# A change to a kernel

A Trainium2 kernel in raw Bass. Each change is traced through the code before it is run; then its result is given, and at the end why.

## The inputs

From the reference program:

~~~python
D_MODEL = 1024
BATCH = 1
SEQ = 2048
DEPTH = 1
HEAD_DIM = 64
N_Q_HEADS = 16
N_KV_HEADS = 4
GROUP = N_Q_HEADS // N_KV_HEADS
ATTN_WIDTH = N_Q_HEADS * HEAD_DIM
KV_WIDTH = N_KV_HEADS * HEAD_DIM
WINDOW = 128
BLOCK = 128
ROT_DIM = HEAD_DIM // 4
ROPE_THETA = 500000.0
NEG_INF = -1e30
LRU_WIDTH = 1024
LRU_BLOCKS = 16
LRU_BLOCK_W = LRU_WIDTH // LRU_BLOCKS
CONV_W = 4
LRU_C = 8.0
MIX_WIDTH = ATTN_WIDTH + LRU_WIDTH
IN_DIM = ATTN_WIDTH + 2 * KV_WIDTH + ATTN_WIDTH + 2 * LRU_WIDTH
SPLITS = tuple(np.cumsum([ATTN_WIDTH, KV_WIDTH, KV_WIDTH, ATTN_WIDTH, LRU_WIDTH]).tolist())
EPS = 1e-6
kernel_name = "hymba_swa_sink_rglru_hybrid"
_drawn_inputs = setup_inputs
def setup_inputs(seed: int = 0) -> dict:
    key = jax.random.key(seed)
    ks = jax.random.split(key, 16)
    f32 = jnp.float32
    x = jax.random.normal(ks[0], (BATCH, SEQ, D_MODEL), f32)
    ln_gain = 1.0 + 0.02 * jax.random.normal(ks[1], (DEPTH, D_MODEL), f32)
    w_in = jax.random.normal(ks[2], (DEPTH, D_MODEL, IN_DIM), f32) * D_MODEL ** -0.5
    sinks = 0.5 * jax.random.normal(ks[3], (DEPTH, N_Q_HEADS), f32)
    conv_w = jax.random.normal(ks[4], (DEPTH, CONV_W, LRU_WIDTH), f32) * CONV_W ** -0.5
    conv_b = 0.02 * jax.random.normal(ks[5], (DEPTH, LRU_WIDTH), f32)
    w_rgate = jax.random.normal(ks[6], (DEPTH, LRU_BLOCKS, LRU_BLOCK_W, LRU_BLOCK_W), f32) * LRU_BLOCK_W ** -0.5
    b_rgate = 0.02 * jax.random.normal(ks[7], (DEPTH, LRU_WIDTH), f32)
    w_igate = jax.random.normal(ks[8], (DEPTH, LRU_BLOCKS, LRU_BLOCK_W, LRU_BLOCK_W), f32) * LRU_BLOCK_W ** -0.5
    b_igate = 0.02 * jax.random.normal(ks[9], (DEPTH, LRU_WIDTH), f32)
    a0 = jax.random.uniform(ks[10], (DEPTH, LRU_WIDTH), f32, 0.9, 0.999)
    sig = a0 ** (1.0 / LRU_C)
    lru_lambda = jnp.log(sig) - jnp.log1p(-sig)
    attn_out_gain = 1.0 + 0.02 * jax.random.normal(ks[11], (DEPTH, ATTN_WIDTH), f32)
    lru_out_gain = 1.0 + 0.02 * jax.random.normal(ks[12], (DEPTH, LRU_WIDTH), f32)
    w_out = jax.random.normal(ks[13], (DEPTH, MIX_WIDTH, D_MODEL), f32) * MIX_WIDTH ** -0.5
    final_gain = 1.0 + 0.02 * jax.random.normal(ks[14], (D_MODEL,), f32)
    return {"x": x, "ln_gain": ln_gain, "w_in": w_in, "sinks": sinks,
            "conv_w": conv_w, "conv_b": conv_b, "w_rgate": w_rgate, "b_rgate": b_rgate,
            "w_igate": w_igate, "b_igate": b_igate, "lru_lambda": lru_lambda,
            "attn_out_gain": attn_out_gain, "lru_out_gain": lru_out_gain,
            "w_out": w_out, "final_gain": final_gain}
def setup_inputs(seed=0):
    import zlib
    import numpy as np
    out = dict(_drawn_inputs(seed))
    spreads = {}
    factors = {'sinks': 8.0,
     'b_rgate': 8.0,
     'b_igate': 8.0,
     'attn_out_gain': 5.649,
     'lru_out_gain': 5.897,
     'final_gain': 2.871}
    for name, (base, spread) in spreads.items():
        noise = np.random.default_rng([zlib.crc32(name.encode()), seed]).standard_normal(out[name].shape)
        drawn = base * np.exp(spread * noise) if base else spread * noise
        out[name] = __import__('jax').numpy.asarray(drawn.astype(out[name].dtype))
    for name, factor in factors.items():
        out[name] = (out[name] * factor).astype(out[name].dtype)
    return out
~~~

## The kernel

This version passes the check below. Parts that the changes do not touch are left out, as marked.

~~~python
from contextlib import ExitStack
import numpy as np
import concourse.bass as bass
from concourse import mybir
F32 = mybir.dt.float32
F32R = mybir.dt.float32r
BF16 = mybir.dt.bfloat16
U8 = mybir.dt.uint8
ALU = mybir.AluOpType
ACT = mybir.ActivationFunctionType
AXX = mybir.AxisListType.X
P = 128
SEQ, D = 2048, 1024
KC = D // P
HD = 64
KV, GQ = 4, 4
BLK = 128
ROT = HD // 4
T = 512
NBLK = T // BLK
NQUART = SEQ // T
NITER = NQUART * KV
LRU_W = 1024
UNITS = LRU_W // P // KV
BW = 64
EPS = 1e-6
# ... lines 27 to 32 stand in the diff
COL_Q, COL_K, COL_V = 0, 1024, 1024 + KV * HD
COL_GA = COL_V + KV * HD
# ... lines 35 to 38 left out
WSLOTS = 3
# ... lines 40 to 49 left out
class Signal:
    def __init__(self, ctx, nc, name, per, unit=1, lead=1, ahead=0):
        self.sem = ctx.enter_context(nc.semaphore(name))
        self.name, self.per, self.unit, self.lead, self.count = name, per, unit, lead, 0
        self.prime = (lead * per - ahead) * unit
        self.ahead = ahead
    def at(self, n, k):
        return self.sem, n * (self.per * self.unit) + (self.lead * self.per + k) * self.unit
    def one(self):
        self.count += 1
        return self.sem, self.unit
    def checked(self, bodies, beyond=0):
        assert self.count == bodies * self.per + self.ahead + beyond, (self.name, self.count, self.per)
def hymba_kernel(nc, x, ln_gain, w_in, sinks, conv_w, conv_b, w_rgate, b_rgate, w_igate, b_igate,
# ... lines 64 to 77 stand in the diff
            return ctx.enter_context(nc.sbuf_tensor(name, shape, dt))
        def sem(name):
            return ctx.enter_context(nc.semaphore(name))
        def signal(name, per, unit=1, ahead=0):
            s = Signal(ctx, nc, name, per, unit, lead=2, ahead=ahead)
            signals.append(s)
# ... lines 84 to 96 stand in the diff
        cap = sb("cap", [P, 2, BLK])
        sink_all = sb("sink_all", [P, KV * GQ])
# ... lines 99 to 105 left out
        k_carry, o_low = kc_ol[0:HD], kc_ol[HD:]
# ... lines 107 to 110 left out
        v_carry = sb("v_carry", [P, KV, HD])
# ... lines 112 to 119 left out
        p_hi_c = sb("p_hi_c", [P, GQ, BLK], F32R)
        p_lo_c = sb("p_lo_c", [P, GQ, BLK], F32R)
# ... lines 122 to 135 stand in the diff
        gw_raw = sb("gw_raw", [P, UNITS, 2, P])
        gw_hi = sb("gw_hi", [P, UNITS, 2, P], F32R)
        gw_lo = sb("gw_lo", [P, UNITS, 2, P], F32R)
        ring = ctx.enter_context(nc.psum_tensor("ring", [P, RING, T], F32))
        ps_s = ctx.enter_context(nc.psum_tensor("ps_s", [P, GQ, 2 * BLK], F32))
        ps_t = ctx.enter_context(nc.psum_tensor("ps_t", [P, GQ, BLK], F32))
        ps_v = ctx.enter_context(nc.psum_tensor("ps_v", [P, GQ, BLK], F32))
        primed = sem("primed")
        consts_in = sem("consts_in")
        zeroed = sem("zeroed")
# ... lines 146 to 151 left out
        pro = [pro_x_in, pro_sq, pro_ms, pro_root, pro_rs, pro_norm, pro_T, pro_hi, pro_lo]
        table_in = sem("table_in")
        settled = sem("settled")
        w_in_dma = [signal(f"w_in_dma{s}", 4 if s == 0 else 3, 16, ahead=2 if s == 0 else 1)
                    for s in range(WSLOTS)]
# ... lines 157 to 162 left out
        x_in = signal("x_in", 1, 16)
        x_sq = signal("x_sq", 1)
        x_ms = signal("x_ms", 1)
        x_root = signal("x_root", 1)
        x_rs = signal("x_rs", 1)
        x_norm = signal("x_norm", 1)
# ... lines 169 to 196 left out
        p_low = signal("p_low", NBLK)
# ... lines 198 to 202 left out
        ya_done = signal("ya_done", NBLK)
        ya_out = signal("ya_out", 1, 16)
        sq_made = signal("sq_made", 4)
        sq_added = signal("sq_added", 4)
        xl_prev = signal("xl_prev", UNITS)
        xl_in = signal("xl_in", UNITS)
        u_conv = signal("u_conv", 3 * UNITS)
        xl_kept = signal("xl_kept", UNITS)
# ... lines 211 to 216 left out
        one_minus = signal("one_minus", UNITS)
# ... lines 218 to 220 left out
        scanned = signal("scanned", UNITS)
        h_kept = signal("h_kept", UNITS)
# ... lines 223 to 229 stand in the diff
        def bank_free(n, r):
            before = (r - RING) % NR
            late = 0 if r >= RING else 1
# ... lines 233 to 239 stand in the diff
                        quarter_start(qp, par)
                    eng.sem_inc(settled, 1)
                    with eng.Fori(0, KV - 1) as g:
# ... lines 243 to 252 stand in the diff
            chan = lambda v: v.rearrange("o (u p) -> p (o u)", p=P)
            sp.dma_start(ident[:, :], identity).then_inc(consts_in, 16)
            sp.dma_start(gain_row[:, :], ln_gain.broadcast_to([P, D])).then_inc(consts_in, 16)
            sp.dma_start(sink_all[:, :], sinks.broadcast_to([P, KV * GQ])).then_inc(consts_in, 16)
            with nc.allow_non_contiguous_dma(reason="per-channel parameters, a few KB once"):
                for i in range(CONV):
                    sp.dma_start(prm[:, :, C_W0 + i], conv_w[0, i:i + 1, :].rearrange(
# ... lines 260 to 268 stand in the diff
                             w_in[0, :, bass.ds(col, P)].rearrange("(k p) c -> p k c", p=P)
                             ).then_inc(*w_in_dma[i % WSLOTS].one())
            def load_next(n, g):
                sp.wait_ge(*w_low.at(n, KVG + 1 - WSLOTS))
# ... lines 273 to 308 left out
                load_next(n, following)
# ... lines 310 to 338 stand in the diff
                pool.wait_ge(*i_x.at(n, u + 1))
                nc.gpsimd.tensor_tensor(ri[u][:, :], ri[u][:, :], hs[u][:, :], ALU.mult
# ... lines 341 to 354 left out
            def sine_q(n, j):
                pool.wait_ge(*q_turn.at(n, 2 * j + 2))
                nc.gpsimd.tensor_tensor(swp[:, :], swp[:, :], sinT[:, :], ALU.mult
                                        ).then_inc(*q_sin.one())
# ... lines 359 to 398 stand in the diff
                m, i = (n, i) if i < NG else (n + 1, i - NG)
                s = i % WSLOTS
                act.wait_ge(*w_in_dma[s].at(m, W_DMA_AT[i]))
# ... lines 402 to 411 left out
            def square_x(n, xin, xsq, free):
                act.wait_ge(*xin)
                act.wait_ge(*free)
                nc.scalar.activation(a2[:, :].bitcast(BF16), xb[:, :], ACT.Square, accum_out=xs[:, 0:1]
                                     ).then_inc(*xsq.one())
# ... lines 417 to 477 left out
            def body(n, g, par, qp, following, nxt_par):
# ... lines 479 to 507 left out
                def lru_in(u):
# ... lines 509 to 517 stand in the diff
                                         ).then_inc(*ring_act.one())
                def high_u(u):
                    act.wait_ge(*u_conv.at(n, 3 * u + 3))
                    act.wait_ge(*ring_ready.at(n, R_I0 + 1 if u else R_I1 + 1 - NR))
# ... lines 522 to 529 stand in the diff
                    act.wait_ge(*ring_ready.at(n, (R_R0, R_R1)[u] + 1))
                    act.wait_ge(*scanned.at(n, u + 1 - UNITS))
                    act.sem_inc(settled, 1)
                    nc.scalar.activation(ra[u][:, :], bank((R_R0, R_R1)[u]), ACT.Tanh, scale=0.5,
                                         bias=prm[:, G, C_BR:C_BR + 1]).then_inc(*ring_act.one())
# ... lines 535 to 547 left out
                    act.sem_inc(settled, 1)
                    nc.scalar.activation(ri[u][:, :], bank((R_I0, R_I1)[u]), ACT.Tanh, scale=0.5,
                                         bias=prm[:, G, C_BI:C_BI + 1]).then_inc(*ring_act.one())
# ... lines 551 to 558 stand in the diff
                act.wait_ge(*ring_ready.at(n, R_I1 + 1 - NR))
                nc.scalar.activation(gw_hi[:, :, :, :], gw_raw[:, :, :, :], ACT.Copy).then_inc(*gw_high.one())
# ... lines 561 to 572 stand in the diff
                root_x(n, x_ms.at(n, 1), x_root)
# ... lines 574 to 622 left out
        def _(dve):
# ... lines 624 to 637 left out
# ... lines 638 to 644 stand in the diff
# ... lines 645 to 659 left out
            def stat_x(sq_in, xms):
                dve.wait_ge(*sq_in)
                nc.vector.tensor_scalar(xs[:, 1:2], xs[:, 0:1], 1.0 / D, EPS, ALU.mult, ALU.add
                                        ).then_inc(*xms.one())
# ... lines 664 to 763 left out
            def body(n, g, par, qp, following, nxt_par):
# ... lines 765 to 807 left out
                def gather_o(b):
# ... lines 809 to 817 left out
                    y = ya[:, :, b * BLK:(b + 1) * BLK]
# ... lines 819 to 827 stand in the diff
                    for i in range(3):
# ... lines 829 to 838 stand in the diff
                    nc.vector.tensor_tensor(u_lo[:, :], cu[u][:, :], f(u_hi[:, :]), ALU.subtract
# ... lines 840 to 846 stand in the diff
                    stt(out=hs[u][:, :], in0=a2[:, :], scalar=1.0, in1=hs[u][:, :], op0=ALU.add,
                        op1=ALU.mult).then_inc(*one_minus.one())
# ... lines 849 to 851 left out
                def lru_scan(u):
                    G = g * UNITS + u
                    dve.wait_ge(*scan_in.at(n, u + 1))
                    dve.wait_ge(*h_kept.at(n, u))
                    dve.wait_ge(*one_minus.at(n, u + 1))
                    nc.vector.tensor_tensor_scan(hs[u][:, :], ra[u][:, :], ri[u][:, :], h_carry[:, G, :],
                                                 ALU.mult, ALU.add).then_inc(*scanned.one())
# ... lines 859 to 865 stand in the diff
                nc.vector.tensor_tensor(gw_lo[:, :, :, :], gw_raw[:, :, :, :], f(gw_hi[:, :, :, :]),
                                        ALU.subtract).then_inc(*gw_low.one())
# ... lines 868 to 878 stand in the diff
# ... lines 879 to 922 left out
        def _(pe):
# ... lines 924 to 954 left out
            def body(n, g, par, qp, following, nxt_par):
                def score(b):
# ... lines 957 to 960 left out
                    for h in range(GQ):
                        for k, st, sp_ in ((k_hi, True, False), (k_lo, False, True)):
# ... lines 963 to 970 stand in the diff
                    last.then_inc(*p_T.one())
# ... lines 972 to 992 left out
                def turn_x():
                    pe.wait_ge(*x_norm.at(n, 1))
                    for half in range(2):
                        pe.wait_ge(*bank_free(n, R_XT0 + half))
                        for k in range(4):
                            c = half * 4 + k
                            last = nc.tensor.transpose(bank(R_XT0 + half)[:, k * P:(k + 1) * P],
                                                       xb[:, c * P:(c + 1) * P], ident[:, :])
                        last.then_inc(*ring_ready.one())
                project(n, XL0, par)
# ... lines 1003 to 1008 stand in the diff
# ... lines 1009 to 1028 left out
            iterations(pe, body)
        for sig in signals:
            if sig is not s_cap:
# ... lines 1032 to 1038 stand in the diff
        def sem(name):
# ... lines 1040 to 1074 stand in the diff
        x_in = [signal(f"x_in_b{s}", 1, 16) for s in range(2)]
        product = signal("product", 2)
        added = signal("added", 4)
        sq_done = signal("sq_done", 2)
        mean = signal("mean", 2)
# ... lines 1080 to 1231 stand in the diff
    inv = np.float32(500000.0) ** (-np.arange(0, ROT, 2, dtype=np.float32) / np.float32(ROT))
# ... lines 1233 to 1264 left out
~~~

## The check

Each version is built for the chip and then run in the instruction-level simulator with its race detector on. The run must end, and the outputs must be finite and agree with the reference within bounds. A version can fail by a data race, a semaphore race, a deadlock, NaN or inf, wrong values, a read of memory that it has not written, or a refusal by the build. The simulator fills memory that was never written with NaN and refuses most reads of bytes that still belong to an earlier tile.

## Change 1, to the kernel above

~~~diff
--- before.py
+++ after.py
@@ -27,6 +27,7 @@
 MIX = 2048
 EC = MIX // P
 NTOK = SEQ // P
+LAG = 4
 CONV = 4
 BIG = 3.0e38
 NEG = -1.0e30
@@ -64,14 +65,25 @@
                  lru_lambda, attn_out_gain, lru_out_gain, w_out, final_gain,
                  rope_cos, rope_sin, first_cap, identity, out):
     y_dram = nc.dram_tensor("y_scratch", (EC, P, SEQ), F32, kind="Internal").ap()
-    sq_dram = nc.dram_tensor("sq_scratch", (P, 2, SEQ), F32, kind="Internal").ap()
     with ExitStack() as top:
-        ident = top.enter_context(nc.sbuf_tensor("ident", [P, P], F32))
+        def sb(name, shape, dt=F32):
+            return top.enter_context(nc.sbuf_tensor(name, shape, dt))
+        ident = sb("ident", [P, P])
+        ones = sb("ones", [P, 1])
+        w_raw = sb("w_raw", [P, WSLOTS, KC * P])
+        egain = sb("egain", [P, EC])
+        acc = sb("acc", [P, 2, 2, T])
+        sums = sb("sums", [P, 2, NTOK + NBLK])
+        shared = (ident, ones, w_raw, egain, acc, sums)
         phase_a(nc, x, ln_gain, w_in, sinks, conv_w, conv_b, w_rgate, b_rgate, w_igate, b_igate,
-                lru_lambda, rope_cos, rope_sin, first_cap, identity, y_dram, sq_dram, ident)
-        phase_b(nc, x, attn_out_gain, lru_out_gain, w_out, final_gain, y_dram, sq_dram, out)
+                lru_lambda, attn_out_gain, lru_out_gain, w_out, rope_cos, rope_sin, first_cap, identity,
+                y_dram, shared)
+        phase_b(nc, x, w_out, final_gain, y_dram, out, shared)
 def phase_a(nc, x, ln_gain, w_in, sinks, conv_w, conv_b, w_rgate, b_rgate, w_igate, b_igate,
-            lru_lambda, rope_cos, rope_sin, first_cap, identity, y_dram, sq_dram, ident):
+            lru_lambda, attn_out_gain, lru_out_gain, w_out, rope_cos, rope_sin, first_cap, identity,
+            y_dram, shared):
+    ident, ones, w_raw_flat, egain, acc, sums = shared
+    w_raw = w_raw_flat[:, :, :].rearrange("p s (k c) -> p s k c", k=KC)
     with ExitStack() as ctx:
         signals = []
         def sb(name, shape, dt=F32):
@@ -84,13 +96,11 @@
             return s
         h_hi = sb("h_hi", [P, 2, KC, T], F32R)
         h_lo = sb("h_lo", [P, 2, KC, T], F32R)
-        w_raw = sb("w_raw", [P, WSLOTS, KC, P])
         w_hi = sb("w_hi", [P, WSLOTS, KC, P], F32R)
         w_lo = sb("w_lo", [P, WSLOTS, KC, P], F32R)
         xb = sb("xb", [P, D])
         gain_row = sb("gain_row", [P, D])
         xs = sb("x_stat", [P, 4])
-        acc = sb("acc", [P, 2, T])
         cosT = sb("cosT", [P, T])
         sinT = sb("sinT", [P, T])
         prev_mask = sb("prev_mask", [P, GQ, BLK], U8)
@@ -122,14 +132,14 @@
         o_sb = sb("o_sb", [P, 2, BLK])
         ya = sb("ya", [P, 2, T])
         sq = sb("sq", [P, T])
-        xl = [sb(f"xl{u}", [P, CONV - 1 + T]) for u in range(UNITS)]
+        xl = sb("xl", [P, CONV - 1 + T])
         cu = [sb(f"cu{u}", [P, T]) for u in range(UNITS)]
         u_hi = sb("u_hi", [P, T], F32R)
         u_lo = sb("u_lo", [P, T], F32R)
         ra = [sb(f"ra{u}", [P, T]) for u in range(UNITS)]
         a2 = sb("a2", [P, T])
         ri = [sb(f"ri{u}", [P, T]) for u in range(UNITS)]
-        gl = [sb(f"gl{u}", [P, T]) for u in range(UNITS)]
+        gl = sb("gl", [P, T])
         hs = [sb(f"hs{u}", [P, T]) for u in range(UNITS)]
         x_carry = sb("x_carry", [P, LRU_W // P, CONV - 1])
         h_carry = sb("h_carry", [P, LRU_W // P, 1])
@@ -223,7 +233,8 @@
         gl_tanh = signal("gl_tanh", UNITS)
         yl_done = signal("yl_done", UNITS)
         yl_out = [signal(f"yl_out{u}", 1, 16) for u in range(UNITS)]
-        acc_out = sem("acc_out")
+        stat_sum = signal("stat_sum", 1)
+        stat_kept = signal("stat_kept", 1)
         acc_zero = sem("acc_zero")
         bank = lambda r: ring[:, r % RING, :]
         f = lambda ap: ap.bitcast(F32)
@@ -233,7 +244,7 @@
             if before in FREED_BY_ACT:
                 return ring_act.at(n, FREED_BY_ACT.index(before) + 1 - late * len(FREED_BY_ACT))
             return ring_dve.at(n, FREED_BY_DVE.index(before) + 1 - late * len(FREED_BY_DVE))
-        def iterations(eng, body, quarter_start=None, quarter_end=None):
+        def iterations(eng, body, quarter_start=None):
             with eng.Fori(0, NQUART // 2) as qp:
                 for par in range(2):
                     if quarter_start:
@@ -243,10 +254,7 @@
                         body(qp * (2 * KV) + (g + par * KV), g, par, qp, g + 1, par)
                     eng.sem_inc(settled, 1)
                     body(qp * (2 * KV) + (KV - 1 + par * KV), KV - 1, par, qp, 0, 1 - par)
-                    if quarter_end:
-                        quarter_end(qp, par)
-                        eng.sem_inc(settled, 1)
-        N_CONST = 12
+        N_CONST = 14
         block = ctx.enter_context(nc.Block())
         @block.sync
         def _(sp):
@@ -260,9 +268,12 @@
                         "o (u p) -> p (o u)", p=P)).then_inc(consts_in, 16)
                 for col, v in ((C_CB, conv_b), (C_BR, b_rgate), (C_BI, b_igate), (C_LAM, lru_lambda)):
                     sp.dma_start(prm[:, :, col], chan(v)).then_inc(consts_in, 16)
+                for i, v in enumerate((attn_out_gain, lru_out_gain)):
+                    sp.dma_start(egain[:, i * (EC // 2):(i + 1) * (EC // 2)],
+                                 v.rearrange("o (e p) -> p (o e)", p=P)).then_inc(consts_in, 16)
             sp.dma_start(cap[:, :, :], first_cap).then_inc(consts_in, 16)
             sp.wait_ge(primed, 1)
-            sp.wait_ge(zeroed, 7)
+            sp.wait_ge(zeroed, 9)
             def load_group(n, i, col):
                 sp.wait_ge(*w_low.at(n, i + 1 - WSLOTS))
                 sp.dma_start(w_raw[:, i % WSLOTS, :, :],
@@ -310,29 +321,28 @@
             iterations(sp, body)
             for s in range(WSLOTS):
                 sp.wait_ge(*w_low.at(NITER, s + 1 - WSLOTS))
-                sp.sem_inc(w_in_dma[s].sem, w_in_dma[s].per * 16)
+                sp.dma_start(w_raw_flat[:, s, :], w_out[0, s * P:(s + 1) * P, :]).then_inc(w_in_dma[s].sem, 16)
         @block.gpsimd
         def _(pool):
             for s in signals + pro:
                 pool.sem_inc(s.sem, s.prime)
             pool.sem_inc(primed, 1)
-            for ap in (k_carry, v_carry[:, :, :], x_carry[:, :, :], h_carry[:, :, :], gw_raw[:, :, :, :]):
+            for ap in (k_carry, v_carry[:, :, :], x_carry[:, :, :], h_carry[:, :, :], gw_raw[:, :, :, :],
+                       acc[:, :, :, :]):
                 nc.gpsimd.memset(ap, 0.0).then_inc(zeroed, 1)
-            nc.gpsimd.memset(acc[:, :, :], 0.0).then_inc(acc_zero, 1)
-            pool.wait_ge(acc_zero, 1)
-            pool.dma_start(sq_dram[:, :, 0:T], acc[:, :, :]).then_inc(acc_out, 16)
+            nc.gpsimd.memset(ones[:, :], 1.0).then_inc(zeroed, 1)
             def quarter_start(qp, par):
                 q = qp * 2 + par
-                pool.wait_ge(acc_out, q * 16 + 16)
+                pool.wait_ge(*stat_sum.at(qp * (2 * KV) + par * KV, 0))
                 pool.sem_inc(settled, 1)
-                nc.gpsimd.memset(acc[:, :, :], 0.0).then_inc(acc_zero, 1)
-                pool.wait_ge(acc_zero, q + 2)
-            def add_square(n, i, y, which, ready):
+                nc.gpsimd.memset(acc[:, par, :, :], 0.0).then_inc(acc_zero, 1)
+                pool.wait_ge(acc_zero, q + 1)
+            def add_square(n, par, i, y, which, ready):
                 pool.wait_ge(*ready)
                 pool.wait_ge(*sq_added.at(n, i))
                 nc.gpsimd.tensor_tensor(sq[:, :], y, y, ALU.mult).then_inc(*sq_made.one())
                 pool.wait_ge(*sq_made.at(n, i + 1))
-                nc.gpsimd.tensor_tensor(acc[:, which, :], acc[:, which, :], sq[:, :], ALU.add
+                nc.gpsimd.tensor_tensor(acc[:, par, which, :], acc[:, par, which, :], sq[:, :], ALU.add
                                         ).then_inc(*sq_added.one())
             def lru_tail(n, u):
                 pool.wait_ge(*root.at(n, u + 1))
@@ -359,40 +369,33 @@
             def body(n, g, par, qp, following, nxt_par):
                 lru_tail(n, 0)
                 lru_tail(n, 1)
-                lru_gate(n, 0)
+                lru_gate(n, par, 0)
                 p_current(n, 0)
                 p_current(n, 1)
                 if nxt_par != par:
                     pool.wait_ge(table_in, (qp * 2 + par + 2) * 32)
                 sine_k(n)
                 p_current(n, 2)
-                lru_gate(n, 1)
+                lru_gate(n, par, 1)
                 sine_q(n, 0)
                 p_current(n, 3)
                 sine_q(n, 1)
-                attention_squares(n)
-            def attention_squares(n):
+                attention_squares(n, par)
+            def attention_squares(n, par):
                 pool.wait_ge(*ya_done.at(n, NBLK))
                 for j in range(2):
-                    add_square(n, 2 + j, ya[:, j, :], 0, ya_done.at(n, NBLK))
-            def lru_gate(n, u):
+                    add_square(n, par, 2 + j, ya[:, j, :], 0, ya_done.at(n, NBLK))
+            def lru_gate(n, par, u):
                 pool.wait_ge(*h_kept.at(n, u + 1))
                 pool.wait_ge(*ring_dve.at(n, FREED_BY_DVE.index((R_GL0, R_GL1)[u]) + 1))
-                nc.gpsimd.tensor_tensor(hs[u][:, :], hs[u][:, :], gl[u][:, :], ALU.mult
+                nc.gpsimd.tensor_tensor(hs[u][:, :], hs[u][:, :], gl[:, :], ALU.mult
                                         ).then_inc(*yl_done.one())
-                add_square(n, u, hs[u][:, :], 1, yl_done.at(n, u + 1))
-            def quarter_end(qp, par):
-                n0 = qp * (2 * KV) + (par + 1) * KV
-                q = qp * 2 + par
-                pool.wait_ge(*sq_added.at(n0, 0))
-                pool.sem_inc(settled, 1)
-                pool.dma_start(sq_dram[:, :, bass.ds(q * T, T)], acc[:, :, :]).then_inc(acc_out, 16)
+                add_square(n, par, u, hs[u][:, :], 1, yl_done.at(n, u + 1))
             pool.wait_ge(table_in, 32)
             sine_k(-1)
             sine_q(-1, 0)
             sine_q(-1, 1)
-            iterations(pool, body, quarter_start, quarter_end)
-            pool.wait_ge(acc_out, NQUART * 16 + 16)
+            iterations(pool, body, quarter_start)
         @block.scalar
         def _(act):
             def split_w(n, i):
@@ -509,9 +512,9 @@
                     r = (R_XL0, R_XL1)[u]
                     G = g * UNITS + u
                     act.wait_ge(*ring_ready.at(n, r + 1))
-                    act.wait_ge(*xl_kept.at(n, u + 1 - UNITS))
+                    act.wait_ge(*xl_kept.at(n, u))
                     act.wait_ge(*i_x.at(n, u + 1 - UNITS))
-                    nc.scalar.activation(xl[u][:, CONV - 1:], bank(r), ACT.Copy).then_inc(*xl_in.one())
+                    nc.scalar.activation(xl[:, CONV - 1:], bank(r), ACT.Copy).then_inc(*xl_in.one())
                     act.sem_inc(settled, 1)
                     nc.scalar.activation(cu[u][:, :], bank(r), ACT.Identity,
                                          scale=prm[:, G, C_W3:C_W3 + 1], bias=prm[:, G, C_CB:C_CB + 1]
@@ -522,8 +525,8 @@
                     nc.scalar.activation(u_hi[:, :], cu[u][:, :], ACT.Copy).then_inc(*u_high.one())
                 def gate_l(u):
                     act.wait_ge(*ring_ready.at(n, (R_GL0, R_GL1)[u] + 1))
-                    act.wait_ge(*yl_done.at(n, u + 1 - UNITS))
-                    nc.scalar.activation(gl[u][:, :], bank((R_GL0, R_GL1)[u]), ACT.Tanh, scale=0.5
+                    act.wait_ge(*yl_done.at(n, u))
+                    nc.scalar.activation(gl[:, :], bank((R_GL0, R_GL1)[u]), ACT.Tanh, scale=0.5
                                          ).then_inc(*gl_tanh.one())
                 def decays(u):
                     G = g * UNITS + u
@@ -551,8 +554,6 @@
                 def lru_root(u):
                     act.wait_ge(*one_minus.at(n, u + 1))
                     nc.scalar.activation(hs[u][:, :], hs[u][:, :], ACT.Sqrt).then_inc(*root.one())
-                act.wait_ge(*one_minus.at(n, 0))
-                square_x(n, x_in.at(n, 1), x_sq, x_norm.at(n, 0))
                 lru_in(0)
                 split_w(n, GA0)
                 act.wait_ge(*gw_dma.at(n, 4))
@@ -561,12 +562,14 @@
                 high_u(0)
                 gate_l(0)
                 split_w(n, GA1)
+                act.wait_ge(*one_minus.at(n, 0))
+                square_x(n, x_in.at(n, 1), x_sq, x_norm.at(n, 0))
                 lru_in(1)
                 s_copy(0)
                 decays(0)
+                high_u(1)
                 split_w(n, GL1)
                 s_exp(0)
-                high_u(1)
                 gate_a(0)
                 decays(1)
                 s_copy(1)
@@ -638,7 +641,7 @@
             nc.vector.tensor_scalar(prev_mask[:, :, :], cap[:, 0, :].unsqueeze(1).broadcast_to([P, GQ, BLK]),
                                     0.0, None, ALU.is_lt).then_inc(zeroed, 1)
             nc.vector.tensor_scalar(col(C_T1), col(C_LAM), -1.0, None, ALU.mult).then_inc(zeroed, 1)
-            dve.wait_ge(zeroed, 7)
+            dve.wait_ge(zeroed, 9)
             done(nc.vector.tensor_tensor(col(C_T0), col(C_LAM), col(C_T1), ALU.min))
             dve.wait_ge(prm_act, 1)
             done(nc.vector.tensor_scalar(col(C_T0), col(C_T1), 1.0, None, ALU.add))
@@ -819,9 +822,9 @@
                     nc.vector.tensor_tensor(y, y, o_sb[:, :, :], ALU.mult).then_inc(*ya_done.one())
                 def conv(u):
                     G = g * UNITS + u
-                    dve.wait_ge(*u_conv.at(n, 3 * u + 3 - 3 * UNITS))
-                    dve.wait_ge(*xl_kept.at(n, u + 1 - UNITS))
-                    nc.vector.tensor_scalar(xl[u][:, 0:CONV - 1], x_carry[:, G, :], 1.0, None, ALU.mult
+                    dve.wait_ge(*u_conv.at(n, 3 * u))
+                    dve.wait_ge(*xl_kept.at(n, u))
+                    nc.vector.tensor_scalar(xl[:, 0:CONV - 1], x_carry[:, G, :], 1.0, None, ALU.mult
                                             ).then_inc(*xl_prev.one())
                     dve.wait_ge(*xl_prev.at(n, u + 1))
                     dve.wait_ge(*ring_act.at(n, FREED_BY_ACT.index((R_XL0, R_XL1)[u]) + 1))
@@ -829,10 +832,10 @@
                         tap = 2 - i
                         if i:
                             dve.wait_ge(*u_conv.at(n, 3 * u + i))
-                        stt(out=cu[u][:, :], in0=xl[u][:, tap:tap + T],
+                        stt(out=cu[u][:, :], in0=xl[:, tap:tap + T],
                             scalar=prm[:, G, C_W0 + tap:C_W0 + tap + 1], in1=cu[u][:, :], op0=ALU.mult,
                             op1=ALU.add).then_inc(*u_conv.one())
-                    nc.vector.tensor_scalar(x_carry[:, G, :], xl[u][:, T:], 1.0, None, ALU.mult
+                    nc.vector.tensor_scalar(x_carry[:, G, :], xl[:, T:], 1.0, None, ALU.mult
                                             ).then_inc(*xl_kept.one())
                 def low_u(u):
                     dve.wait_ge(*u_high.at(n, u + 1))
@@ -840,7 +843,7 @@
                                             ).then_inc(*u_low.one())
                 def silu_l(u):
                     dve.wait_ge(*gl_tanh.at(n, u + 1))
-                    stt(out=gl[u][:, :], in0=gl[u][:, :], scalar=1.0, in1=bank((R_GL0, R_GL1)[u]),
+                    stt(out=gl[:, :], in0=gl[:, :], scalar=1.0, in1=bank((R_GL0, R_GL1)[u]),
                         op0=ALU.add, op1=ALU.mult).then_inc(*ring_dve.one())
                 def lru_mid(u):
                     dve.wait_ge(*decay.at(n, 3 * u + 3))
@@ -859,7 +862,6 @@
                     dve.wait_ge(*scanned.at(n, u + 1))
                     nc.vector.tensor_scalar(h_carry[:, G, :], hs[u][:, T - 1:], 1.0, None, ALU.mult
                                             ).then_inc(*h_kept.one())
-                stat_x(x_sq.at(n, 1), x_ms)
                 conv(0)
                 split_w(n, GA0)
                 dve.wait_ge(*gw_high.at(n, 1))
@@ -868,11 +870,16 @@
                 low_u(0)
                 silu_l(0)
                 split_w(n, GA1)
+                stat_x(x_sq.at(n, 1), x_ms)
                 conv(1)
                 softmax_a(0)
+                dve.wait_ge(*stat_sum.at(n, 1))
+                dve.sem_inc(settled, 1)
+                nc.vector.tensor_scalar(sums[:, :, bass.ds(n, 1)], ps_t[:, 0, 0:2].unsqueeze(2), 1.0, None,
+                                        ALU.mult).then_inc(*stat_kept.one())
+                low_u(1)
                 lru_mid(0)
                 split_w(n, GL1)
-                low_u(1)
                 softmax_b(0)
                 silu_a(0)
                 lru_mid(1)
@@ -963,8 +970,18 @@
                             last = mm(ps_s[:, h, :], q_st[:, h, b * BLK:(b + 1) * BLK],
                                       k[:, b * BLK:(b + 2) * BLK], start=st, stop=sp_)
                     last.then_inc(*scores.one())
+                def sum_squares():
+                    pe.wait_ge(*sq_added.at(n, 0))
+                    pe.wait_ge(*p_low.at(n, 0))
+                    for which in range(2):
+                        last = mm(ps_t[:, 0, which:which + 1],
+                                  acc[:, 1 - par, which, bass.ds(g * BLK, BLK)], ones[:, :],
+                                  start=True, stop=True)
+                    last.then_inc(*stat_sum.one())
                 def turn_p(b):
                     pe.wait_ge(*p_norm.at(n, b + 1))
+                    if b == 0:
+                        pe.wait_ge(*stat_kept.at(n, 1))
                     pe.wait_ge(*p_low.at(n, b))
                     for h in range(GQ):
                         last = nc.tensor.transpose(ps_t[:, h, :], s_sb[:, b % 2, h, :], ident[:, :])
@@ -1003,6 +1020,7 @@
                 project(n, GL0, par)
                 project(n, XL1, par)
                 score(0)
+                sum_squares()
                 gates(0)
                 project(n, GA0, par)
                 gates(1)
@@ -1032,7 +1050,8 @@
                 sig.checked(4, WSLOTS if sig in (w_high, w_low) else 0)
         for sig in pro:
             sig.checked(1)
-def phase_b(nc, x, attn_out_gain, lru_out_gain, w_out, final_gain, y_dram, sq_dram, out):
+def phase_b(nc, x, w_out, final_gain, y_dram, out, shared):
+    ident, ones, wo_raw, egain, acc_sq, sums = shared
     with ExitStack() as ctx:
         def sb(name, shape, dt=F32):
             return ctx.enter_context(nc.sbuf_tensor(name, shape, dt))
@@ -1040,35 +1059,30 @@
             return ctx.enter_context(nc.semaphore(name))
         wo_hi = sb("wo_hi", [P, EC, D], F32R)
         wo_lo = sb("wo_lo", [P, EC, D], F32R)
-        wo_raw = sb("wo_raw", [P, 2, D])
         y_raw = sb("y_raw", [P, EC, P])
         y_hi = sb("y_hi", [P, 2, EC, P], F32R)
         y_lo = sb("y_lo", [P, 2, EC, P], F32R)
-        sqs = sb("sqs", [P, 2, SEQ])
         res = sb("res", [P, 2, D])
         fgain = sb("fgain", [P, D])
         junk = sb("junk_b", [P, D], BF16)
-        egain = sb("egain", [P, EC])
-        ones = sb("ones", [P, 1])
         rms = sb("rms", [P, 2, NTOK])
         stat = sb("stat", [P, 2, 4])
         acc = ctx.enter_context(nc.psum_tensor("acc_b", [P, 2, 2, 2, D // 2], F32))
-        stat_ps = acc[:, 1, 0, 0, 0:2 * NTOK]
+        stat_ps = acc[:, 1, 0, 0, 0:2 * NBLK]
         signals = []
         def signal(name, per, unit=1):
             s = Signal(ctx, nc, name, per, unit)
             signals.append(s)
             return s
         primed = sem("primed_b")
-        consts_in = sem("consts_in_b")
-        ones_set = sem("ones_set")
+        fgain_in = sem("fgain_in")
         stat_done = sem("stat_done")
         rms_step = sem("rms_step")
         rms_root = sem("rms_root")
         settled = sem("settled_b")
-        wo_in = [signal(f"wo_in{s}", 1, 16) for s in range(2)]
-        wo_high = signal("wo_high", 2)
-        wo_low = signal("wo_low", 2)
+        wo_in = [signal(f"wo_in{s}", 1, 16) for s in range(WSLOTS)]
+        wo_high = signal("wo_high", 1)
+        wo_low = signal("wo_low", 1)
         y_in = signal("y_in", 2, 16)
         y_high = signal("y_high", 2)
         y_low = signal("y_low", 2)
@@ -1080,152 +1094,190 @@
         rooted = signal("rooted", 2)
         recip = signal("recip", 2)
         normed = signal("normed", 2)
+        res_free = [signal(f"res_free{s}", 1) for s in range(2)]
         stored = [Signal(ctx, nc, f"stored{s}", 1, 16, lead=0) for s in range(2)]
         f = lambda ap: ap.bitcast(F32)
-        N_CONST = 4
+        STEPS = NTOK // 2
+        TURNS = EC // WSLOTS
+        at_step = lambda m, s: bass.ds(m * (2 * P) + s * P, P)
         block = ctx.enter_context(nc.Block())
-        def store(pool, m, s):
-            pool.wait_ge(*normed.at(m, s + 1))
-            pool.sem_inc(settled, 1)
-            pool.dma_start(out[0, bass.ds(m * (2 * P) + s * P, P), :], res[:, s, :]
-                         ).then_inc(*stored[s].one())
         @block.sync
         def _(sp):
-            with nc.allow_non_contiguous_dma(reason="per-channel gains, once"):
-                for i, v in enumerate((attn_out_gain, lru_out_gain)):
-                    sp.dma_start(egain[:, i * (EC // 2):(i + 1) * (EC // 2)],
-                                 v.rearrange("o (e p) -> p (o e)", p=P)).then_inc(consts_in, 16)
-            sp.dma_start(sqs[:, :, :], sq_dram).then_inc(consts_in, 16)
+            sp.wait_ge(primed, 1)
+            def load_y(m, s):
+                sp.wait_ge(*y_low.at(m, s))
+                sp.dma_start(y_raw[:, :, :], y_dram[:, :, at_step(m, s)].rearrange("e p t -> p e t")
+                             ).then_inc(*y_in.one())
+            def load_x(m, s):
+                sp.wait_ge(*res_free[s].at(m, 0))
+                sp.dma_start(res[:, s, :], x[0, at_step(m, s), :]).then_inc(*x_in[s].one())
+            def load_w(i, s):
+                sp.wait_ge(*wo_low.at(i * WSLOTS + (s - WSLOTS), 1))
+                sp.dma_start(wo_raw[:, s, :], w_out[0, bass.ds(i * (WSLOTS * P) + s * P, P), :]
+                             ).then_inc(*wo_in[s].one())
+            load_y(0, 0)
+            load_y(0, 1)
+            with sp.Fori(1, TURNS) as i:
+                for s in range(WSLOTS):
+                    load_w(i, s)
+            for s in range(EC - TURNS * WSLOTS):
+                load_w(TURNS, s)
+            for s in range(2):
+                load_x(0, s)
             sp.dma_start(fgain[:, :], final_gain.rearrange("(o d) -> o d", o=1).broadcast_to([P, D])
-                         ).then_inc(consts_in, 16)
-            sp.wait_ge(primed, 1)
-            with sp.Fori(0, EC // 2) as i:
+                         ).then_inc(fgain_in, 16)
+            with sp.Fori(1, STEPS) as m:
                 for s in range(2):
-                    sp.wait_ge(*wo_low.at(i, s - 1))
-                    sp.dma_start(wo_raw[:, s, :], w_out[0, bass.ds(i * (2 * P) + s * P, P), :]
-                                 ).then_inc(*wo_in[s].one())
-            with sp.Fori(0, NTOK // 2) as m:
-                for s in range(2):
-                    sp.wait_ge(*y_low.at(m, s))
-                    sp.dma_start(y_raw[:, :, :], y_dram[:, :, bass.ds(m * (2 * P) + s * P, P)].rearrange(
-                        "e p t -> p e t")).then_inc(*y_in.one())
-                    sp.wait_ge(*stored[s].at(m, 0))
-                    sp.dma_start(res[:, s, :], x[0, bass.ds(m * (2 * P) + s * P, P), :]
-                                 ).then_inc(*x_in[s].one())
-            sp.wait_ge(*y_low.at(NTOK // 2, 0))
+                    load_y(m, s)
+                    load_x(m, s)
+            sp.wait_ge(*y_low.at(STEPS, 0))
             sp.sem_inc(y_in.sem, 16)
         @block.gpsimd
         def _(pool):
             for s in signals:
                 pool.sem_inc(s.sem, s.prime)
             pool.sem_inc(primed, 1)
-            nc.gpsimd.memset(ones[:, :], 1.0).then_inc(ones_set, 1)
-            with pool.Fori(0, NTOK // 2) as m:
+            with pool.Fori(0, STEPS) as m:
                 for s in range(2):
-                    store(pool, m, s)
-            for s in range(2):
-                pool.wait_ge(*stored[s].at(NTOK // 2, 0))
+                    pool.wait_ge(*normed.at(m, s + 1))
+                    pool.sem_inc(settled, 1)
+                    pool.dma_start(out[0, at_step(m, s), :], res[:, s, :]).then_inc(*stored[s].one())
+                    pool.wait_ge(*stored[s].at(m, 1))
+                    pool.sem_inc(res_free[s].sem, 1)
         @block.scalar
         def _(act):
             act.wait_ge(primed, 1)
-            act.wait_ge(consts_in, N_CONST * 16)
-            with act.Fori(0, EC // 2) as i:
-                for s in range(2):
-                    e = i * 2 + s
-                    act.wait_ge(*wo_in[s].at(i, 1))
-                    act.sem_inc(settled, 1)
-                    nc.scalar.activation(wo_hi[:, e, :], wo_raw[:, s, :], ACT.Copy,
-                                         scale=egain[:, bass.ds(e, 1)]).then_inc(*wo_high.one())
-            act.wait_ge(rms_step, 2)
-            nc.scalar.activation(rms[:, :, :], rms[:, :, :], ACT.Sqrt).then_inc(rms_root, 1)
             def high_y(m, s):
                 act.wait_ge(*y_in.at(m, s + 1))
                 act.wait_ge(*product.at(m, s - 1))
                 nc.scalar.activation(y_hi[:, s, :, :], y_raw[:, :, :], ACT.Copy).then_inc(*y_high.one())
+            def high_w(i, s):
+                e = i * WSLOTS + s
+                act.wait_ge(*wo_in[s].at(i, 0))
+                act.sem_inc(settled, 1)
+                nc.scalar.activation(wo_hi[:, e, :] if type(e) is int else
+                                     wo_hi[:, bass.ds(e, 1), :].rearrange("p o d -> p (o d)"),
+                                     wo_raw[:, s, :], ACT.Copy, scale=egain[:, bass.ds(e, 1)]
+                                     ).then_inc(*wo_high.one())
+            def mean_square(m, s):
+                act.wait_ge(*added.at(m, 2 * s + 2))
+                nc.scalar.activation(junk[:, :], res[:, s, :], ACT.Square, accum_out=stat[:, s, 0:1]
+                                     ).then_inc(*sq_done.one())
+                act.wait_ge(*mean.at(m, s + 1))
+                nc.scalar.activation(stat[:, s, 2:3], stat[:, s, 1:2], ACT.Sqrt).then_inc(*rooted.one())
             high_y(0, 0)
-            with act.Fori(0, NTOK // 2) as m:
+            for s in range(WSLOTS):
+                high_w(0, s)
+            high_y(0, 1)
+            with act.Fori(1, TURNS) as i:
+                for s in range(WSLOTS):
+                    high_w(i, s)
+            for s in range(EC - TURNS * WSLOTS):
+                high_w(TURNS, s)
+            act.wait_ge(rms_step, 2)
+            nc.scalar.activation(rms[:, :, :], rms[:, :, :], ACT.Sqrt).then_inc(rms_root, 1)
+            high_y(1, 0)
+            mean_square(0, 0)
+            mean_square(0, 1)
+            with act.Fori(1, STEPS) as m:
                 for s in range(2):
-                    if s == 0:
-                        high_y(m, 1)
-                    else:
-                        high_y(m + 1, 0)
-                    act.wait_ge(*added.at(m, 2 * s + 2))
-                    nc.scalar.activation(junk[:, :], res[:, s, :], ACT.Square, accum_out=stat[:, s, 0:1]
-                                         ).then_inc(*sq_done.one())
-                    act.wait_ge(*mean.at(m, s + 1))
-                    nc.scalar.activation(stat[:, s, 2:3], stat[:, s, 1:2], ACT.Sqrt).then_inc(*rooted.one())
+                    high_y(m + s, 1 - s)
+                    mean_square(m, s)
         @block.vector
         def _(dve):
             stt = nc.vector.scalar_tensor_tensor
             dve.wait_ge(primed, 1)
-            dve.wait_ge(consts_in, N_CONST * 16)
-            with dve.Fori(0, EC // 2) as i:
-                for s in range(2):
-                    e = i * 2 + s
-                    dve.wait_ge(*wo_high.at(i, s + 1))
-                    stt(out=wo_lo[:, e, :], in0=wo_raw[:, s, :], scalar=egain[:, bass.ds(e, 1)],
-                        in1=f(wo_hi[:, e, :]), op0=ALU.mult, op1=ALU.subtract).then_inc(*wo_low.one())
-            dve.wait_ge(stat_done, 1)
-            st = stat_ps.rearrange("p (g t) -> p g t", g=2)
-            for g, k in ((0, 4.0), (1, 16.0)):
-                nc.vector.tensor_scalar(rms[:, g, :], st[:, g, :], 1.0 / 1024, k * EPS, ALU.mult, ALU.add
-                                        ).then_inc(rms_step, 1)
-            dve.wait_ge(rms_root, 1)
-            nc.vector.reciprocal(rms[:, :, :], rms[:, :, :]).then_inc(rms_step, 1)
-            dve.wait_ge(rms_step, 3)
             def low_y(m, s):
                 dve.wait_ge(*y_high.at(m, s + 1))
                 nc.vector.tensor_tensor(y_lo[:, s, :, :], y_raw[:, :, :], f(y_hi[:, s, :, :]), ALU.subtract
                                         ).then_inc(*y_low.one())
+            def low_w(i, s):
+                e = i * WSLOTS + s
+                dve.wait_ge(*wo_high.at(e, 1))
+                at = lambda w: w[:, bass.ds(e, 1), :].rearrange("p o d -> p (o d)")
+                stt(out=at(wo_lo), in0=wo_raw[:, s, :], scalar=egain[:, bass.ds(e, 1)],
+                    in1=f(at(wo_hi)), op0=ALU.mult, op1=ALU.subtract).then_inc(*wo_low.one())
+            def finish(m, s):
+                dve.wait_ge(*product.at(m, s + 1))
+                dve.wait_ge(*x_in[s].at(m, 1))
+                r = res[:, s, :].rearrange("p (h c) -> p h c", h=2)
+                for g in range(2):
+                    if g:
+                        dve.wait_ge(*added.at(m, 2 * s + 1))
+                    stt(out=r, in0=acc[:, s, g, :, :], scalar=rms[:, g, bass.ds(m * 2 + s, 1)], in1=r,
+                        op0=ALU.mult, op1=ALU.add).then_inc(*added.one())
+                dve.wait_ge(*sq_done.at(m, s + 1))
+                nc.vector.tensor_scalar(stat[:, s, 1:2], stat[:, s, 0:1], 1.0 / D, EPS, ALU.mult, ALU.add
+                                        ).then_inc(*mean.one())
+                dve.wait_ge(*rooted.at(m, s + 1))
+                nc.vector.reciprocal(stat[:, s, 3:4], stat[:, s, 2:3]).then_inc(*recip.one())
+                dve.wait_ge(*recip.at(m, s + 1))
+                stt(out=res[:, s, :], in0=res[:, s, :], scalar=stat[:, s, 3:4], in1=fgain[:, :],
+                    op0=ALU.mult, op1=ALU.mult).then_inc(*normed.one())
+            dve.wait_ge(stat_done, 1)
+            nc.vector.tensor_scalar(sums[:, :, NTOK:], stat_ps.rearrange("p (g t) -> p g t", g=2), 1.0, None,
+                                    ALU.mult).then_inc(rms_step, 1)
             low_y(0, 0)
-            with dve.Fori(0, NTOK // 2) as m:
+            for s in range(WSLOTS):
+                low_w(0, s)
+            low_y(0, 1)
+            with dve.Fori(1, TURNS) as i:
+                for s in range(WSLOTS):
+                    low_w(i, s)
+            for s in range(EC - TURNS * WSLOTS):
+                low_w(TURNS, s)
+            dve.wait_ge(rms_step, 1)
+            for g, k in ((0, 4.0), (1, 16.0)):
+                nc.vector.tensor_scalar(rms[:, g, :], sums[:, g, NBLK:], 1.0 / 1024, k * EPS, ALU.mult, ALU.add
+                                        ).then_inc(rms_step, 1)
+            dve.wait_ge(rms_root, 1)
+            nc.vector.reciprocal(rms[:, :, :], rms[:, :, :]).then_inc(rms_step, 1)
+            dve.wait_ge(rms_step, 4)
+            dve.wait_ge(fgain_in, 16)
+            low_y(1, 0)
+            finish(0, 0)
+            finish(0, 1)
+            with dve.Fori(1, STEPS) as m:
                 for s in range(2):
-                    if s == 0:
-                        low_y(m, 1)
-                    else:
-                        low_y(m + 1, 0)
-                    dve.wait_ge(*product.at(m, s + 1))
-                    dve.wait_ge(*x_in[s].at(m, 1))
-                    r = res[:, s, :].rearrange("p (h c) -> p h c", h=2)
-                    for g in range(2):
-                        if g:
-                            dve.wait_ge(*added.at(m, 2 * s + 1))
-                        stt(out=r, in0=acc[:, s, g, :, :], scalar=rms[:, g, bass.ds(m * 2 + s, 1)], in1=r,
-                            op0=ALU.mult, op1=ALU.add).then_inc(*added.one())
-                    dve.wait_ge(*sq_done.at(m, s + 1))
-                    nc.vector.tensor_scalar(stat[:, s, 1:2], stat[:, s, 0:1], 1.0 / D, EPS, ALU.mult, ALU.add
-                                            ).then_inc(*mean.one())
-                    dve.wait_ge(*rooted.at(m, s + 1))
-                    nc.vector.reciprocal(stat[:, s, 3:4], stat[:, s, 2:3]).then_inc(*recip.one())
-                    dve.wait_ge(*recip.at(m, s + 1))
-                    stt(out=res[:, s, :], in0=res[:, s, :], scalar=stat[:, s, 3:4], in1=fgain[:, :],
-                        op0=ALU.mult, op1=ALU.mult).then_inc(*normed.one())
+                    low_y(m + s, 1 - s)
+                    finish(m, s)
         @block.tensor
         def _(pe):
-            pe.wait_ge(consts_in, N_CONST * 16)
-            pe.wait_ge(ones_set, 1)
             for g in range(2):
-                for t in range(NTOK):
-                    last = nc.tensor.matmul(stat_ps[:, g * NTOK + t:g * NTOK + t + 1],
-                                            sqs[:, g, t * P:(t + 1) * P], ones[:, :], start=True, stop=True)
+                for t in range(NBLK):
+                    last = nc.tensor.matmul(stat_ps[:, g * NBLK + t:g * NBLK + t + 1],
+                                            acc_sq[:, (NQUART - 1) % 2, g, t * P:(t + 1) * P], ones[:, :],
+                                            start=True, stop=True)
             last.then_inc(stat_done, 1)
-            pe.wait_ge(rms_step, 2)
             pe.wait_ge(primed, 1)
-            with pe.Fori(0, NTOK // 2) as m:
+            def chunk(s, e):
+                g = e // (EC // 2)
+                for j, (y, w) in enumerate(((y_hi, wo_hi), (y_hi, wo_lo), (y_lo, wo_hi))):
+                    for h in range(2):
+                        last = nc.tensor.matmul(acc[:, s, g, h, :], y[:, s, e, :],
+                                                w[:, e, h * (D // 2):(h + 1) * (D // 2)],
+                                                start=(e % (EC // 2) == 0 and j == 0),
+                                                stop=(e % (EC // 2) == EC // 2 - 1 and j == 2))
+                return last
+            pe.wait_ge(*y_low.at(0, 1))
+            for e in range(EC + LAG):
+                if e < EC:
+                    pe.wait_ge(*wo_low.at(e, 1))
+                    last = chunk(0, e)
+                    if e == EC - 1:
+                        last.then_inc(*product.one())
+                if e == LAG:
+                    pe.wait_ge(*y_low.at(0, 2))
+                    pe.wait_ge(rms_step, 1)
+                if e >= LAG:
+                    last = chunk(1, e - LAG)
+            last.then_inc(*product.one())
+            with pe.Fori(1, STEPS) as m:
                 for s in range(2):
                     pe.wait_ge(*y_low.at(m, s + 1))
                     pe.wait_ge(*added.at(m, 2 * s + 2 - 4))
                     for e in range(EC):
-                        if s == 0:
-                            pe.wait_ge(*wo_low.at(e // 2, e % 2 + 1))
-                        g = e // (EC // 2)
-                        for j, (y, w) in enumerate(((y_hi, wo_hi), (y_hi, wo_lo), (y_lo, wo_hi))):
-                            for h in range(2):
-                                last = nc.tensor.matmul(
-                                    acc[:, s, g, h, :], y[:, s, e, :],
-                                    w[:, e, h * (D // 2):(h + 1) * (D // 2)],
-                                    start=(e % (EC // 2) == 0 and j == 0),
-                                    stop=(e % (EC // 2) == EC // 2 - 1 and j == 2))
+                        last = chunk(s, e)
                     last.then_inc(*product.one())
 def rope_tables():
     half = ROT // 2
~~~

### Trace

1. Hunks in order.
 - `LAG = 4`; `sq_dram` removed; `ident, ones, w_raw, egain, acc, sums` become tensors shared by both phases.
 - `acc` becomes `[P, 2, 2, T]`; `xl` and `gl` shrink to one buffer each.
 - `acc_out` is replaced by `stat_sum` and `stat_kept`; `quarter_end` goes; `N_CONST` 12 to 14; `zeroed` 7 to 9.
 - SP's tail loads `w_out` rows into `w_raw` instead of a bare `sem_inc`.
 - Pool: parity-indexed `acc`, new `quarter_start`.
 - ACT and DVE: waits for `xl` and `gl`; `square_x`, `stat_x`, `high_u(1)`, `low_u(1)` moved; DVE copies sums out of `ps_t`.
 - PE: `sum_squares` into `ps_t`, extra wait in `turn_p`.
 - Phase B: three weight slots, step 0 peeled and interleaved, `res_free`, statistics from `sums`, `rms_step` recounted.

2. Constants. SP's `consts_in` increments: 3 + 4 + 4 + 2 + 1 = 14, equal to `N_CONST`. `zeroed`: six zero memsets, one for `ones`, two from DVE, which is 9. Both close.

3. `acc` over quarters. `lead=2`, so `stat_sum.at(n, 0)` is n + 2. At q = 0 the wait is 2, met by the prime. At q = 1 (n = 4) it is 6: sums of bodies 0 to 3, which read `acc[:, 1 - 0]`, are done before `acc[:, 1]` is cleared. At q = 3 it is 14: bodies 8 to 11 are done. `acc_zero` then reaches q + 1, as waited. PE's `sq_added.at(n, 0)` is 4n + 8, every square before body n. At n = 0 that is only the prime, so does PE read `acc[:, 1]` before the memset? PE first projects weights that SP loads after `sp.wait_ge(zeroed, 9)`. Closed.

4. `ps_t`. PE writes columns 0:2 after `p_low.at(n, 0)`, the condition `turn_p` itself uses. DVE reads after `stat_sum.at(n, 1)`, and `turn_p(0)` waits for `stat_kept.at(n, 1)`. Column n of `sums` holds token block n − 4. Phase B fills 16 to 19 from parity 1, the last quarter's, and reads `sums[:, g, NBLK:]`, columns 4 to 19. The mapping is right.

5. Single `xl`. Can ACT's `lru_in(1)` overwrite `xl[:, 3:]` while `conv(0)` reads it? It waits for `xl_kept.at(n, 1)`, and `high_u(0)`, earlier on ACT, waited for `u_conv.at(n, 3)`. For the next body `high_u(1)` does the same. The prefix copy waits for `u_conv.at(n, 3 * u)` and `xl_kept.at(n, u)`. Closed.

6. Single `gl`. `gate_l(1)` waits for `yl_done.at(n, 1)`, which is Pool's `lru_gate(n, par, 0)`, behind `lru_tail(n, 1)` and so behind `root.at(n, 2)`. That needs ACT to issue `lru_root(1)` before `gate_l(1)`. Those calls are among the left-out lines, so nothing is concluded.

7. Moved statistics. `square_x` still waits for `one_minus.at(n, 0)` before using `a2` and still precedes `decays(0)`; `stat_x` follows it through `x_sq`. `high_u(1)` waits for the gates of unit 0 before replacing `u_hi`, and `low_u(1)` follows `u_high`. No cycle shows in the printed order: `gates(0)` needs unit 0's halves, not unit 1's.

8. SP's tail. Does one +16 replace `per * 16`? The removed wait and the old increment served ACT's splits of (16, 0..2), each in its own slot. If `W_DMA_AT` is 1 for the first load of each slot, one unit suffices; its definition is left out. The 1024 columns fit a slot. Since ACT and DVE read these slots before phase A ends, the data would also have landed for phase B.

9. Phase B space, in bytes per partition: shared 512 + 4 + 12288 + 64 + 8192 + 160 = 21220; `wo_hi`, `wo_lo` 131072; `y_raw` 8192; `y_hi`, `y_lo` 32768; `res` 8192; `fgain` 4096; `junk` 2048; `rms`, `stat` 160. The total is 207748, under about 212992 usable by the Trainium skill's SBUF page.

10. Weights in phase B. `lead=1`. `high_w(0, s)` needs 16, the prime; i = 1 needs 32, the first load; e = 15 is `load_w(5, 0)`, row 1920. `load_w(1, 0)` waits for `wo_low` = 0 + 2, the split of e = 0. `low_w` waits for e + 2 on `wo_high`. All agree.

11. Pipeline. `load_y(0, 1)` waits for 3, after `low_y(0, 0)`. PE starts at `y_low` 3; at e = 4 it waits for `y_low` 4 and `rms_step` 1 before writing the bank that held `stat_ps`. `product` reaches 3 after chunk (0, 15) and 4 after chunk (1, 15). The final `high_y(8, 0)` needs 19 units: 2 primed, 16 loaded, 1 by SP's `sem_inc`. `res_free[s]` reaches m + 1 only after store m − 1 has completed. Closed.

12. `rms_step`, recounted. DVE's increments in order: the copy of `stat_ps` into `sums` gives 1; `rms[:, 0, :]` gives 2; `rms[:, 1, :]` gives 3; the reciprocal gives 4, matching DVE's new `dve.wait_ge(rms_step, 4)`. PE's wait for 1 matches the copy. ACT has `act.wait_ge(rms_step, 2)` and then `nc.scalar.activation(rms[:, :, :], rms[:, :, :], ACT.Sqrt)`. Before the change the two `rms` writes were counts 1 and 2, so 2 covered both. Now 2 is reached after group 0 only.

13. Does another wait order group 1's write before the Sqrt? ACT's preceding waits in phase B are `primed`, `wo_in`, `y_in`, `product` and `rms_step`. The last low split of DVE precedes both `rms` writes, and ACT's `high_w(5, 0)` depends on an earlier one still. DVE issues the group 1 write directly after group 0 without waiting for ACT; `rms_root` is waited for only afterwards. So DVE's write of `rms[:, 1, :]` and ACT's read and write of the same 64 bytes per partition have no order. The Trainium skill's overview calls engines independent unless a semaphore stands between them. This suspicion stays open and becomes the finding.

14. Weighing. The missing order exists on every schedule. If ACT really reads first, it would meet unwritten bytes or finish with an unrooted half; otherwise the unordered pair itself is what the race detector reports. The unseen `gate_l(1)` position could only add an earlier hang, and no printed line shows one. The forecast is a data race on `rms` between VectorE's second statistic and ScalarE's Sqrt.

Verdict before the run: it fails with a data race (chance of passing: 4 in 100).

### Result

The version was refused by the build.

~~~text
AssertionError: a register-held lhsT / LDWEIGHTS address is not supported with float32 operands
  line 1047, in _: iterations(pe, body)
  line 254, in iterations: body(qp * (2 * KV) + (g + par * KV), g, par, qp, g + 1, par)
  line 1023, in body: sum_squares()
  line 977, in sum_squares: last = mm(ps_t[:, 0, which:which + 1],
~~~

## Trying a fix

The build rejects the change's `sum_squares`. Line 254 passes the `eng.Fori(0, KV - 1)` counter g, so `acc[:, 1 - par, which, bass.ds(g * BLK, BLK)]` is a float32 lhsT at a register-held address; line 977 starts that `mm`. The matmul needs a fixed lhsT address. Swapping operands would put sums along a row. Pool can instead copy both 128-column slices into `sq`, idle between bodies, without new space. The copy must follow `sq_added.at(n, 0)` and the startup memset; PE must follow the copy, and `add_square` must follow PE's read. Phase B's statistics and `chunk` use fixed lhsT slices. Separately, steps 12 and 13 hold: ScalarE waits for `rms_step` 2, but group 1's statistic makes it 3. That wait is corrected too.

~~~diff
--- before.py
+++ after.py
@@ -236,4 +236,5 @@
         stat_sum = signal("stat_sum", 1)
         stat_kept = signal("stat_kept", 1)
+        stat_in = signal("stat_in", 1)
         acc_zero = sem("acc_zero")
         bank = lambda r: ring[:, r % RING, :]
@@ -368,6 +369,11 @@
                                         ).then_inc(*q_sin.one())
             def body(n, g, par, qp, following, nxt_par):
+                pool.wait_ge(*sq_added.at(n, 0))
+                pool.sem_inc(settled, 1)
+                nc.gpsimd.tensor_copy(sq[:, 0:2 * BLK].rearrange("p (w c) -> p w c", w=2),
+                                      acc[:, 1 - par, :, bass.ds(g * BLK, BLK)]).then_inc(*stat_in.one())
                 lru_tail(n, 0)
                 lru_tail(n, 1)
+                pool.wait_ge(*stat_sum.at(n, 1))
                 lru_gate(n, par, 0)
                 p_current(n, 0)
@@ -396,4 +402,5 @@
             sine_q(-1, 0)
             sine_q(-1, 1)
+            pool.wait_ge(zeroed, 9)
             iterations(pool, body, quarter_start)
         @block.scalar
@@ -972,9 +979,9 @@
                     last.then_inc(*scores.one())
                 def sum_squares():
-                    pe.wait_ge(*sq_added.at(n, 0))
+                    pe.wait_ge(*stat_in.at(n, 1))
                     pe.wait_ge(*p_low.at(n, 0))
                     for which in range(2):
                         last = mm(ps_t[:, 0, which:which + 1],
-                                  acc[:, 1 - par, which, bass.ds(g * BLK, BLK)], ones[:, :],
+                                  sq[:, which * BLK:(which + 1) * BLK], ones[:, :],
                                   start=True, stop=True)
                     last.then_inc(*stat_sum.one())
@@ -1175,5 +1182,5 @@
             for s in range(EC - TURNS * WSLOTS):
                 high_w(TURNS, s)
-            act.wait_ge(rms_step, 2)
+            act.wait_ge(rms_step, 3)
             nc.scalar.activation(rms[:, :, :], rms[:, :, :], ACT.Sqrt).then_inc(rms_root, 1)
             high_y(1, 0)
~~~

Only Pool's copy now uses g; both lhsT slices are fixed. `stat_in` is incremented once in each of four traced bodies. Pool reaches its copy after the previous squares, and PE issues `sum_squares` before the gates that Pool's tails likely need, so the waits should close no cycle. `rms_step` 3 covers both statistics. Remaining risks are the unseen position of `gate_l(1)`, a refusal of the register-addressed Pool source, and one more semaphore. Chance of passing: 77 in 100.

The patched version passed the check.

The run confirms that staging in `sq` passes the check; the patched version was not run on a chip. It cures the refusal: PE's `lhsT` slices are fixed. It gives up PE's direct read of `acc` and ties up `sq` until PE has read it. No run tested `act.wait_ge(rms_step, 3)` alone. "Only Pool's copy now uses g" is false: `G = g * UNITS + u` remains.

## Why change 1 failed

The deciding rule is that a float32 stationary operand may not have its address in a register; it is taken from the refusal itself. It does not concern Pool's copy: the patched version passes with a register-held source there. Before change 1, phase B read `sqs[:, g, t * P:(t + 1) * P]` under Python loops, so every address was static.

On a chip. The build refuses this version, so no program exists and nothing reaches a chip.

The trace in hindsight. No step checked the operand legality of the new matmul. Step 4 came nearest: it treated `sum_squares` only for the order on `ps_t` and the column mapping. The printed `Fori(0, KV - 1) as g` and the `F32` default of `sb` showed a register offset on a float32 `lhsT`. The refusal rule itself is printed only in the message.

Step 14 ranked the race first, although a build refusal precedes any run. The order that steps 12 and 13 found missing is missing in the code, but no run showed that race, since the failing version was never built. The patched version makes the wait 3. Step 8 speaks of a removed wait, which is false: the diff keeps `sp.wait_ge(*w_low.at(NITER, s + 1 - WSLOTS))` and replaces only the `sem_inc`.

To carry over. When a change adds a float32 matmul, or alters the `lhsT` of one, inside a body that `Fori` calls, check whether the `lhsT` slice depends on the loop register, before tracing semaphores. Refusals by the build come before any race.
